# A change to a kernel

A Trainium2 kernel in raw Bass. Each change is traced through the code before it is run; then its result is given, and at the end why.

## The inputs

From the reference program:

~~~python
D_MODEL = 1024
BATCH = 1
SEQ = 1024
DEPTH = 1
HEAD_DIM = 64
NSA_HEADS = 8
NSA_KV_GROUPS = 2
CMP_BLOCK = 32
CMP_STRIDE = 16
CMP_HIDDEN = 256
SLC_BLOCK = 64
SLC_TOPK = 16
WINDOW = 512
FOX_HEADS = 4
DIFF_HEADS = 4
DIFF_QK_DIM = HEAD_DIM // 2
N_GROUPS = 4
EXPERTS_PER_GROUP = 8
N_EXPERTS = N_GROUPS * EXPERTS_PER_GROUP
TOPK_IN_GROUP = 2
D_EXPERT = 256
Q_BLOCK = 128
SLC_Q_BLOCK = 64
RMS_EPS = 1e-6
NEG_INF = -1e30
FORCE_SCORE = 1e4
NSA_Q = NSA_HEADS * HEAD_DIM
NSA_KV = NSA_KV_GROUPS * HEAD_DIM
NSA_GATE = NSA_HEADS * 3
FOX_W = FOX_HEADS * HEAD_DIM
DIFF_W = DIFF_HEADS * HEAD_DIM
MIX_WIDTH = NSA_Q + FOX_W + DIFF_W
IN_WIDTHS = (NSA_Q, NSA_KV, NSA_KV, NSA_KV, NSA_KV, NSA_KV, NSA_KV, NSA_GATE,
             FOX_W, FOX_W, FOX_W, FOX_HEADS, DIFF_W, DIFF_W, DIFF_W)
D_IN = sum(IN_WIDTHS)
kernel_name = "hybrid_nsa_fox_diff_hmoe"
_drawn_inputs = setup_inputs
def setup_inputs(seed: int = 0) -> dict:
    key = jax.random.key(seed)
    ks = jax.random.split(key, 24)
    L, D = DEPTH, D_MODEL
    def nrm(k, shape, fan_in):
        return jax.random.normal(k, shape, jnp.float32) * fan_in ** -0.5
    def small(k, shape, s):
        return s * jax.random.normal(k, shape, jnp.float32)
    return {
        'x': jax.random.normal(ks[0], (BATCH, SEQ, D), jnp.float32),
        'norm_attn': 1.0 + small(ks[1], (L, D), 0.02),
        'w_in': nrm(ks[2], (L, D, D_IN), D),
        'b_gate': small(ks[3], (L, NSA_GATE), 0.02),
        'b_fgt': 2.0 + 2.0 * jax.random.uniform(ks[4], (L, FOX_HEADS), jnp.float32),
        'cmp_k_pe': small(ks[5], (L, CMP_BLOCK, HEAD_DIM), 0.1),
        'cmp_k_w1': nrm(ks[6], (L, CMP_BLOCK * HEAD_DIM, CMP_HIDDEN), CMP_BLOCK * HEAD_DIM),
        'cmp_k_w2': nrm(ks[7], (L, CMP_HIDDEN, HEAD_DIM), CMP_HIDDEN),
        'cmp_v_pe': small(ks[8], (L, CMP_BLOCK, HEAD_DIM), 0.1),
        'cmp_v_w1': nrm(ks[9], (L, CMP_BLOCK * HEAD_DIM, CMP_HIDDEN), CMP_BLOCK * HEAD_DIM),
        'cmp_v_w2': nrm(ks[10], (L, CMP_HIDDEN, HEAD_DIM), CMP_HIDDEN),
        'diff_lambda': small(ks[11], (L, 4, DIFF_QK_DIM), 0.1),
        'diff_subln': 1.0 + small(ks[12], (L, HEAD_DIM), 0.02),
        'w_out': nrm(ks[13], (L, MIX_WIDTH, D), MIX_WIDTH),
        'norm_ffn': 1.0 + small(ks[14], (L, D), 0.02),
        'w_grp': nrm(ks[15], (L, D, N_GROUPS), D),
        'b_grp': small(ks[16], (L, N_GROUPS), 0.01),
        'w_exp': nrm(ks[17], (L, D, N_EXPERTS), D),
        'b_exp': small(ks[18], (L, N_EXPERTS), 0.01),
        'w_e_gate': nrm(ks[19], (L, N_EXPERTS, D, D_EXPERT), D),
        'w_e_up': nrm(ks[20], (L, N_EXPERTS, D, D_EXPERT), D),
        'w_e_down': nrm(ks[21], (L, N_EXPERTS, D_EXPERT, D), D_EXPERT),
        'norm_final': 1.0 + small(ks[22], (D,), 0.02),
    }
def setup_inputs(seed=0):
    import zlib
    import numpy as np
    out = dict(_drawn_inputs(seed))
    spreads = {}
    factors = {'b_gate': 26.283,
     'cmp_k_pe': 25.965,
     'diff_subln': 3.643,
     'b_grp': 19.354,
     'b_exp': 11.136,
     'norm_final': 7.982,
     'b_fgt': 3.186,
     'cmp_v_pe': 3.623,
     'norm_ffn': 3.685}
    for name, (base, spread) in spreads.items():
        noise = np.random.default_rng([zlib.crc32(name.encode()), seed]).standard_normal(out[name].shape)
        drawn = base * np.exp(spread * noise) if base else spread * noise
        out[name] = jnp.asarray(drawn.astype(out[name].dtype))
    for name, factor in factors.items():
        out[name] = (out[name] * factor).astype(out[name].dtype)
    return out
~~~

## The kernel

This version passes the check below. Parts that the changes do not touch are left out, as marked.

~~~python
import numpy as np
import concourse.bass as bass
from concourse import mybir
from contextlib import ExitStack
SEQ, D = 1024, 1024
P = 128
NT = SEQ // P
KC = D // P
HD = 64
VW = HD + 1
NSA_H, FOX_H, DIFF_H = 8, 4, 4
NCMP = 63
# ... lines 13 to 15 left out
NE, DE = 32, 256
CAP = 96
MAX_OVF = 2 * SEQ // (CAP + 1)
# ... lines 19 to 29 stand in the diff
GELU = 2 * (2 / np.pi) ** 0.5
MIN_ARG = -87.0
ROUND = 1.5 * 2.0 ** 23
# ... lines 33 to 39 stand in the diff
    _o += _w
CONSTS = _o
SMALL = COL["eps"][1]
class Unit:
    def __init__(self, kind, head, u=0):
# ... lines 45 to 49 left out
        lo = (lambda t: max(0, t - 4)) if kind == "Y" else (lambda t: 0)
# ... lines 51 to 117 left out
        self.bank, self.before, last = {}, {}, {}
# ... lines 119 to 148 left out
    def at(self, k):
        return self.base + k if isinstance(self.i, int) else self.i * self.per + (self.base + k)
# ... lines 151 to 153 left out
def program(nc, a, out):
    f32, f32r = mybir.dt.float32, mybir.dt.float32r
    u32, i32 = mybir.dt.uint32, mybir.dt.int32
    ALU, ACT, AX = mybir.AluOpType, mybir.ActivationFunctionType, mybir.AxisListType
    ts = bass.ts
    ctx = ExitStack()
    with ctx:
        BASE = 16512
        def at(name, shape, dt, off):
            return nc.alloc_sbuf_tensor_at(name, shape, dt, offset=BASE + off)
        place = [0]
        def small(name, shape, dt=f32):
            n = 4
            for s in shape[1:]:
                n *= s
            t = at(name, shape, dt, place[0])
            place[0] += (n + 31) // 32 * 32
            return t
        cst = small("cst", [P, CONSTS])
        def C(n, lo=0, hi=None):
            s, e = COL[n]
            return cst[:, s + lo:(e if hi is None else s + hi)]
# ... lines 176 to 189 left out
        r4 = small("r4", [P, 8])
        nlam = small("nlam", [P, 4])
        LG = small("LG", [P, NT, ROUT])
        w12 = small("w12", [P, 2, NT])
# ... lines 194 to 199 stand in the diff
        vcm = small("vcm", [HD, 2, VW])
        KB = 1024
        ZB = 21 * KB + 512
        assert place[0] <= ZB, place[0]
        ZC, ZD, ZE = ZB + 64 * KB, ZB + 89 * KB, ZB + 153 * KB
# ... lines 205 to 259 left out
        def ri(name, shape, dt=f32):
            n = 4
            for s in shape[1:]:
                n *= s
            t = at(name, shape, dt, ZC + _io[0])
            _io[0] += (n + 31) // 32 * 32
            return t
        slf, shi, slo = (ri(n, [P, 2, NT]) for n in ("slf", "shi", "slo"))
# ... lines 268 to 273 stand in the diff
        ej = ri("ej", [P, 1 + MAX_OVF])
        in_tile = ri("in_tile", [P, 2, NT, 3, OCOLS], f32r)
        assert _io[0] <= 16 * KB, _io[0]
        _io[0] = 16 * KB
        ra, rb, rc, el = (ri(n, [P, NT, NE]) for n in ("ra", "rb", "rc", "el"))
        onehot = ri("onehot", [P, 2, NT, NE])
        memb = ri("memb", [P, NT, NE], f32r)
        trisr, onesr = (ri(n, [P, P], f32r) for n in ("trisr", "onesr"))
# ... lines 282 to 287 stand in the diff
        YO = at("YO", [P, 2, D], f32, ZD + 56 * KB)
        XT = at("XT", [P, 2, KC, CAP], f32, ZB + 56 * KB)
        ge = at("ge", [P, 2 * CAP], f32, ZB + 62 * KB)
        gd = at("gd", [P, 2 * CAP], f32, ZB + 62 * KB + 8 * CAP)
        aTh = at("aTh", [P, 2, 2, CAP], f32r, ZE + 30 * KB)
        aTl = at("aTl", [P, 2, 2, CAP], f32r, ZE + 30 * KB + 16 * CAP)
        wdh = [at(f"wdh{p}", [P, 2, D], f32r, o) for p, o in enumerate((ZE, ZB + 24 * KB))]
        dead = (4 * COL["dist"][0] + 31) // 32 * 32
        wgu = [at(f"wgu{q}", [P, KC, 2 * DE], f32, o)
               for q, o in enumerate((ZE + 8 * KB, ZB, ZD, ZD + 24 * KB, ZB + 32 * KB, ZC))]
        WDN = (dead, ZB + 16 * KB, ZD + 16 * KB, ZD + 40 * KB, ZB + 48 * KB, ZC + 16 * KB)
# ... lines 299 to 305 stand in the diff
            for s in shape[1:]:
                n *= s
            t = at(name, shape, dt, _do[0])
# ... lines 309 to 311 left out
        wrow, wdc = late("wrow", [P, NTILES + 1]), late("wdc", [P, 1])
        whl = late("whl", [P, 2, 2, NT], f32r)
        junk3 = at("junk3", [P, D], f32, ZB + 60 * KB)
        PS = ctx.enter_context(nc.psum_tensor("PS", [P, 8, 512], f32))
        T_d = nc.dram_tensor("T_d", [2, 16, P, SEQ], f32).ap()
# ... lines 317 to 321 left out
        def sem(n):
            return ctx.enter_context(nc.semaphore(n))
# ... lines 324 to 350 left out
        dve_did = sem("dve_did")
        act_did = sem("act_did")
        pe_did = sem("pe_did")
# ... lines 354 to 379 left out
        wo_hi = sem("wo_hi")
# ... lines 381 to 397 left out
        we_in = [sem(f"we_in{q}") for q in range(RING)]
# ... lines 399 to 402 left out
        m_gu = sem("m_gu")
        m_cl = sem("m_cl")
        m_e = sem("m_e")
# ... lines 406 to 412 stand in the diff
        y_st = [sem(f"y_st{p}") for p in range(2)]
        ovf_pe = sem("ovf_pe")
# ... lines 415 to 438 left out
            def of(self, name):
                return self.names.index(name) + 1
# ... lines 441 to 450 left out
        DV = Events(dve_did, ["sub", "gl", "gc", "nz", "az", "u", "dm", "rd", "er", "g1", "g24", "gcv", "le", "mn", "lf"]
                    + [f"lb{t}" for t in range(NT)] + ["lamp0", "lamp1", "nlam", "cum"]
                    + [n + "k" for n in blk_d + gelu_d] + [n + "v" for n in blk_d] + ["dg0"]
                    + [n + "v" for n in gelu_d] + ["dg1", "dg2", "kc2k", "dg3", "dg4", "dg5", "dg6", "dg7"]
# ... lines 455 to 463 stand in the diff
                              "fx1", "fx2", "c1v", "fx3", "fx4", "fx5", "fx6", "fx7", "trisr", "onesr",
                              "rge", "re2"])
        PEV = Events(pe_did, ["cum", "hk", "trk", "hv", "fx0", "ok", "trv", "fx1", "fx2", "ov", "fx3", "fx4", "fx5",
                              "fx6", "fx7", "rank_a", "rank_b", "idt", "cnt", "wrow", "ido"])
# ... lines 468 to 473 left out
        def _(sp_):
# ... lines 475 to 499 left out
            def load_z(kv, g):
                for part, z in enumerate((zh, zl)):
                    src = T_d[part, G_KC + kv, g * HD:(g + 1) * HD, :]
# ... lines 503 to 594 left out
            def load_expert(e, q):
                sp_.dma_start(wgu[q][:], a["wgu"][e].rearrange("p (k n) -> p k n", k=KC)).then_inc(we_in[q], 16)
                sp_.dma_start(wdn[q][:], a["wdn"][e].rearrange("p (k n) -> p k n", k=2)).then_inc(we_in[q], 16)
# ... lines 598 to 610 left out
            for t in range(NT):
# ... lines 612 to 618 left out
                if t == 1:
                    sp_.dma_start(wgu[1][:], a["wgu"][TILE[1]].rearrange("p (k n) -> p k n", k=KC)).then_inc(we_in[1], 16)
                if t == 3:
                    sp_.dma_start(wdn[1][:], a["wdn"][TILE[1]].rearrange("p (k n) -> p k n", k=2)).then_inc(we_in[1], 16)
                if t + 1 == NT:
                    sp_.wait_ge(g_mm, 2 * NT)
                    sp_.dma_start(wgu[2][:], a["wgu"][TILE[2]].rearrange("p (k n) -> p k n", k=KC)).then_inc(we_in[2], 16)
                h2_store(t, p)
            sp_.dma_start(wdn[2][:], a["wdn"][TILE[2]].rearrange("p (k n) -> p k n", k=2)).then_inc(we_in[2], 16)
            sp_.dma_start(wdn[3][:], a["wdn"][TILE[3]].rearrange("p (k n) -> p k n", k=2)).then_inc(we_in[3], 16)
            sp_.wait_ge(xg_in[0], 16)
# ... lines 630 to 651 stand in the diff
                    sp_.dma_start(wdn[0][:], a["wdn"][eid].rearrange("p (k n) -> p k n", k=2)).then_inc(ovf_w, 16)
            for p in range(2):
                sp_.wait_ge(y_st[p], 16 * NB // 2)
            sp_.wait_ge(ovf_y, n_ovf + 1)
# ... lines 656 to 662 left out
        def _(pool):
# ... lines 664 to 666 left out
            def newton(col, w, n, count):
                y, v, z = (b[:, col:col + w] for b in (rstd, nv, nz))
                def did(ins, k):
                    ins.then_inc(rs_mid, 1)
                    pool.wait_ge(rs_mid, 4 * count + k)
# ... lines 672 to 775 left out
            pool.wait_ge(dve_did, DV.of("ids"))
            for p in range(2):
                pool.wait_ge(h_st[p], 16 * NT // 2)
            def gather(n):
# ... lines 780 to 785 stand in the diff
                    out=XG[0:CAP, p, :], out_offset=None, in_=h2_d,
                    in_offset=bass.IndirectOffsetOnAxis(ap=ids[0:CAP, col:col + 1], axis=0),
                    bounds_check=SEQ - 1, oob_is_err=False).then_inc(xg_in[p], 16)
            def scatter(n):
                p = n % 2
# ... lines 791 to 811 stand in the diff
                if n >= 4:
                    scatter(n - 4)
            for n in range(NB - 4, NB):
# ... lines 815 to 822 stand in the diff
                    nc.gpsimd.tensor_copy(out=wdc[0:CAP, 0:1], in_=wrow[0:CAP, bass.ds(j + NB, 1)])                      .then_inc(ovf_pool, 1)
                    pool.wait_ge(ovf_pool, 2 * j + 2)
                    apart(pool)
                    pool.indirect_dma_start(
                        out=XG[0:CAP, 0, :], out_offset=None, in_=h2_d,
                        in_offset=bass.IndirectOffsetOnAxis(ap=idc[0:CAP, 0:1], axis=0),
                        bounds_check=SEQ - 1, oob_is_err=False).then_inc(ovf_x, 16)
# ... lines 830 to 839 left out
        def _(act):
            def copy(o, i, **kw):
                return nc.scalar.activation(o, i, ACT.Identity, **kw)
# ... lines 843 to 881 left out
            def w_hi(g, p, k):
                act.wait_ge(w_in[p], k)
                copy(wth[:, p, :], wst[:, p, :]).then_inc(b_whi, 1)
            def t_hi(g, p, j):
                act.wait_ge(t_st[p], 32 * j + 1)
                for h in range(2):
                    act.wait_ge(b_mm, 2 * g + (h + 1))
                    apart(act)
                    nc.scalar.activation(thi[:, p, h * 512:(h + 1) * 512], PS[:, 2 * p + h, :], ACT.Identity,
                                         scale=cst[:, bass.ds(g + COL["scale"][0], 1)]).then_inc(b_hi, 1)
# ... lines 892 to 959 left out
            def exps(x, k):
# ... lines 961 to 967 left out
                if x.kind == "C":
                    ins = nc.scalar.activation(pt[0:HD, (n + 2) % 6, :], PS[0:HD, n % 3, :], ACT.Exp,
                                               scale=C("slopes", x.head, x.head + 1)[0:HD],
# ... lines 971 to 974 left out
                else:
                    h = x.head + (NSA_H if x.kind == "D" else 0)
                    w = 8 * h + j - 4 * c + 4
                    ins = nc.scalar.activation(pt[:, (n + 2) % 6, 0:nt * P], PS[:, n % 3, 0:nt * P], ACT.Exp,
                                               scale=C("slopes", h, h + 1), bias=C("kb", w, w + 1))
# ... lines 980 to 1019 left out
            act.wait_ge(dve_did, DV.of("gs"))
            AC.did("rge", nc.scalar.activation(el[:, :, 0:4], el[:, :, 0:4], ACT.Exp))
            act.wait_ge(dve_did, DV.of("md"))
# ... lines 1023 to 1028 left out
            def m_exp(n):
                act.wait_ge(m_cl, n + 1)
                nc.scalar.activation(ge[:], ge[:], ACT.Exp, scale=-1.0).then_inc(m_e, 1)
            def m_out(n):
                p = n % 2
                act.wait_ge(m_dn, n + 1)
                if n >= 2:
                    act.wait_ge(y_st[p], 16 * (n // 2))
# ... lines 1037 to 1057 stand in the diff
                m_exp(n)
                if n + 1 < NB:
# ... lines 1060 to 1070 stand in the diff
                    x_copy(0).then_inc(ovf_act, 1)
                    act.wait_ge(ovf_w, 32 * j + 32)
                    for c in range(2):
                        copy(wdh[0][:, c, :], wdn[0][:, c, :]).then_inc(ovf_act, 1)
                    act.wait_ge(ovf_dve, 11 * j + 2)
                    nc.scalar.activation(ge[:], ge[:], ACT.Exp, scale=-1.0).then_inc(ovf_act, 1)
                    act.wait_ge(ovf_pe, 3 * j + 3)
                    copy(YO[0:CAP, 0, 0:512], PS[0:CAP, 5, :], scale=wdc[0:CAP, 0:1]).then_inc(ovf_act, 1)
# ... lines 1079 to 1088 left out
        def _(dve):
# ... lines 1090 to 1144 left out
            D_ = lambda n, ins: DV.did(n, ins, dve)
# ... lines 1146 to 1202 left out
                D_("d1" + n, V_.tensor_scalar(out=gc[:], in0=gc[:], scalar1=1.0, scalar2=None, op0=ALU.add))
# ... lines 1204 to 1273 left out
                    ins = V_.scalar_tensor_tensor(out=sh[:, b, :], in0=mx[:, b, 0, :], scalar=-1.0, in1=C("qpos"),
                                                  op0=ALU.mult, op1=ALU.subtract)
# ... lines 1276 to 1423 left out
                D_("rb" + tag, V_.scalar_tensor_tensor(out=rb_, in0=one, scalar=-1e35, in1=el_, op0=ALU.mult,
                                                       op1=ALU.add))
# ... lines 1426 to 1431 left out
            rank = PS[:, 7, 0:NT * NE].rearrange("p (t e) -> p t e", e=NE)
# ... lines 1433 to 1479 left out
            dve.wait_ge(pe_did, PEV.of("idt"))
            D_("ids", V_.tensor_scalar(out=ids[0:CAP, 0:NE], in0=PS[0:CAP, 4, 0:NE], scalar1=float(SEQ), scalar2=None,
                                       op0=ALU.add))
# ... lines 1483 to 1490 left out
            for k in range(2):
                for h in range(2):
                    tt(f"oh_w{k}{h}", oh_w[:, k, :, h, :], onehot[:, k], bc(whl[:, h, k].bitcast(f32), NE), ALU.mult)
            D_("vz", V_.memset(vt[:], 0.0))
            dve.wait_ge(pe_did, PEV.of("cnt"))
            D_("cntb", V_.tensor_copy(out=cntb[:], in_=PS[:, 6, 0:NE]))
# ... lines 1497 to 1531 stand in the diff
                dve.wait_ge(m_tr, n + 3)
# ... lines 1533 to 1535 left out
            def m_gate(n):
                gate, up = halves(n % 2)
                dve.wait_ge(m_gu, n + 1)
                V_.tensor_scalar(out=ge[:], in0=gate, scalar1=MIN_ARG, scalar2=None, op0=ALU.max).then_inc(m_cl, 1)
# ... lines 1540 to 1544 left out
                if 1 <= n < NB - 1:
                    m_x(n + 1)
                chain(V_.tensor_tensor(out=gd[:], in0=gd[:], in1=gate, op=ALU.mult))
                hi, lo = (x[:, n % 2].rearrange("p c t -> p (c t)") for x in (aTh, aTl))
# ... lines 1549 to 1559 stand in the diff
                if n >= 2:
                    dve.wait_ge(y_st[p], 16 * (n // 2))
                col = TILE[n]
# ... lines 1563 to 1606 stand in the diff
                    hi, lo = (x[:, 0].rearrange("p c t -> p (c t)") for x in (aTh, aTl))
# ... lines 1608 to 1613 left out
                    V_.tensor_scalar(out=gd[:], in0=ge[:], scalar1=1.0, scalar2=None, op0=ALU.add).then_inc(ovf_dve, 1)
# ... lines 1615 to 1621 left out
                    V_.tensor_copy(out=hi, in_=gd[:]).then_inc(ovf_dve, 1)
                    dve.wait_ge(ovf_dve, 11 * j + 7)
                    V_.tensor_tensor(out=lo, in0=gd[:], in1=hi.bitcast(f32), op=ALU.subtract).then_inc(ovf_dve, 1)
                    for c in range(2):
                        V_.tensor_tensor(out=wdl[0][:, c, :], in0=wdn[0][:, c, :], in1=wdh[0][:, c, :].bitcast(f32),
                                         op=ALU.subtract).then_inc(ovf_dve, 1)
# ... lines 1628 to 1651 left out
        def _(pe_):
            mm, tp = nc.tensor.matmul, nc.tensor.transpose
# ... lines 1654 to 1902 left out
            def count_tokens(t0, t1, tag):
                pe_.wait_ge(act_did, AC.of("onesr"))
                pe_.wait_ge(dve_did, DV.of("memb" + tag))
                rank = PS[:, 7, 0:NT * NE]
# ... lines 1907 to 1946 left out
            def token_lists(t0, t1, tag):
                for k in range(2):
                    pe_.wait_ge(dve_did, DV.of(f"in_row{k}{tag}"))
# ... lines 1950 to 1959 left out
            for k in range(2):
                pe_.wait_ge(dve_did, DV.of(f"oh_w{k}1"))
# ... lines 1962 to 1965 left out
            PEV.did("wrow", ins)
            def overflow_ids():
                pe_.wait_ge(dve_did, DV.of("wrow"))
# ... lines 1969 to 1975 stand in the diff
            def x_transposes(p):
# ... lines 1977 to 1982 left out
            def up_product(p, q):
                for c in range(KC):
                    for f in range(4):
                        for h in range(2):
                            lo = f * P + h * HD
                            ins = mm(PS[h * HD:(h + 1) * HD, 2 + p, f * CAP:(f + 1) * CAP],
# ... lines 1989 to 2001 stand in the diff
                x_transposes(n % 2).then_inc(m_tr, 1)
# ... lines 2003 to 2033 stand in the diff
                    pe_.wait_ge(ovf_act, 5 * j + 1)
                    pe_.wait_ge(ovf_dve, 11 * j + 1)
                    pe_.wait_ge(ovf_w, 32 * j + 32)
                    up_product(0, 0).then_inc(ovf_pe, 1)
                    pe_.wait_ge(ovf_dve, 11 * j + 10)
                    down_product(0, 0).then_inc(ovf_pe, 1)
# ... lines 2040 to 2043 left out
def constants():
    c = np.zeros((P, CONSTS), np.float32)
    p = np.arange(P)[:, None]
    def put(name, v):
        s, e = COL[name]
        c[:, s:e] = np.broadcast_to(np.asarray(v, np.float32).reshape(-1, e - s) if np.ndim(v) else v, (P, e - s))
# ... lines 2050 to 2059 left out
    sc = np.ones((P, 16))
# ... lines 2061 to 2067 left out
    all_slopes = np.array([slope(h, NSA_H) for h in range(NSA_H)] + [slope(h, DIFF_H) for h in range(DIFF_H)])
    put("kb", (all_slopes[None, :, None] * (p[:, :, None] + P * (np.arange(8) - 6)[None, None])).reshape(P, 96))
    put("cb", (all_slopes[None, :NSA_H, None] * (16 * p[:, :, None] + 31 - 256 - 512 * np.arange(2)[None, None]))
        .reshape(P, 16))
# ... lines 2072 to 2077 stand in the diff
    put("ocol", NE + np.arange(OCOLS))
    put("rows", rank - (CAP - 1) / 2)
    put("thr", CAP * np.arange(1, NTHR + 1))
# ... lines 2081 to 2088 left out
    at, cols = 0, {}
# ... lines 2090 to 2125 left out
~~~

## The check

Each version is built for the chip and then run in the instruction-level simulator with its race detector on. The run must end, and the outputs must be finite and agree with the reference within bounds. A version can fail by a data race, a semaphore race, a deadlock, NaN or inf, wrong values, a read of memory that it has not written, or a refusal by the build. The simulator fills memory that was never written with NaN and refuses most reads of bytes that still belong to an earlier tile. The race detector takes semaphore waits and drains, with what follows from them, as order. Queue order serves between TensorE's matmuls and transposes, except in the row-tile case below; on another engine it does not order a compute instruction's write after an earlier compute instruction's read, whatever the distance. It also counts as data races, when nothing orders them, two engines on one PSUM bank and 32-partition quadrant, reads included; two matmuls from different row tiles of one tiling mode into one bank and quadrant; and two Pool instructions in which different Q7 cores both read or both write the same 16 partitions, the cores being counted from each operand's start partition. A wait on an engine's compute instruction covers its earlier compute instructions. Most reads of SBUF or PSUM bytes last written under another tensor's name are refused, padding included.

## Change 1, to the kernel above

~~~diff
--- before.py
+++ after.py
@@ -19,11 +19,19 @@
 SURE = 2
 NB = NE + SURE
 RING = 6
+EARLY = 8
+HOST = (16, 24)
 ORDER = [NE // 4 * (n % 4) + n // 4 for n in range(NE)]
-TILE = (*ORDER[:16], NE, *ORDER[16:24], NE + 1, *ORDER[24:])
+TILE = (*ORDER[:HOST[0]], NE, *ORDER[HOST[0]:HOST[1]], NE + 1, *ORDER[HOST[1]:])
+LABEL = [ORDER[h - 1] for h in HOST]
+LOAD = [n - sum(n >= h + k for k, h in enumerate(HOST)) for n in range(NB)]
+DONE = [NB - 1 - LOAD[::-1].index(l) for l in range(NE)]
+SLOT = [l % 5 if l < 13 else (5, 3, 4, 0, 1, 2)[(l - 13) % 6] for l in range(NE)]
+USE = [SLOT[:l + 1].count(SLOT[l]) for l in range(NE)]
+PREV = [max((k for k in range(l) if SLOT[k] == SLOT[l]), default=None) for l in range(NE)]
 NTHR = (SEQ - 1) // CAP
-NTILES = NE + MAX_OVF
-OCOLS = MAX_OVF + MAX_OVF % 2
+NTILES = NB + MAX_OVF
+OCOLS = SURE + MAX_OVF + (SURE + MAX_OVF) % 2
 ROUT = 36
 NGL = 28
 WN = (384, 412)
@@ -33,7 +41,7 @@
 G_KC, G_QN, G_QF, G_KS, G_KW, G_KF, G_QD, G_KD = 0, 2, 6, 8, 9, 10, 12, 14
 _CW = [("ident", P), ("scale", 16), ("eps", 1), ("dist", SEQ), ("distw", 640), ("distc", 512), ("tri", P), ("tris", P),
        ("fi4", 4), ("fi32", 32), ("tok", 8), ("thr", NTHR), ("ecap", 32), ("jj", MAX_OVF),
-       ("e31", 32), ("iota", CAP), ("rows", CAP), ("ocol", OCOLS), ("cvalid", 8), ("slopes", 12), ("kb", 96), ("cb", 16), ("qpos", 8)]
+       ("e31", 32), ("iota", CAP), ("rows", CAP), ("ocol", OCOLS), ("cvalid", 8), ("slopes", 12), ("kb", 96), ("cb", 16), ("qpos", 8), ("fie", 32)]
 COL, _o = {}, 0
 for _n, _w in _CW:
     COL[_n] = (_o, _o + _w)
@@ -194,6 +202,7 @@
         ids = small("ids", [P, NTILES + 1], u32)
         idc = small("idc", [P, 1], u32)
         info = small("info", [1, 1 + MAX_OVF], i32)
+        place_e = small("place_e", [1, NE], i32)
         tmpd = small("tmpd", [P, NT, 20])
         lf, lfb = small("lf", [P, NT, 4]), small("lfb", [P, NT, 4])
         kc1, kc2 = small("kc1", [P, 192], f32r), small("kc2", [P, 192], f32r)
@@ -268,6 +277,7 @@
         sel, oh_tok = ri("sel", [P, 2, NT, NE]), ri("oh_tok", [P, 2, NT, NE], f32r)
         cntb = ri("cntb", [P, NE])
         cmp7 = ri("cmp7", [P, NE, NTHR])
+        tops, hosts_ = ri("tops", [P, 8]), ri("hosts_", [P, 13, NE])
         vt = ri("vt", [P, 2, 16 + NE])
         eb = ri("eb", [P, NE])
         cj = ri("cj", [P, MAX_OVF, NE])
@@ -282,6 +292,8 @@
         s8 = ri("s8", [P, 8, NT])
         g4a, g4b = ri("g4a", [P, NT, 4]), ri("g4b", [P, NT, 4])
         assert _io[0] <= 25 * KB, _io[0]
+        moved = at("moved", [P, 4, 6, NE], f32, ZC + 3 * 8 * NT)
+        picked = at("picked", [P, 4, 6, NE], f32, ZC + 16 * KB)
         in_row = at("in_row", [P, 2, NT, CAP], f32r, ZE + 24 * KB)
         oh_w = at("oh_w", [P, 2, NT, 2, NE], f32r, ZE)
         XG = at("XG", [P, 2, D], f32, ZD + 48 * KB)
@@ -299,7 +311,7 @@
         wdn = [at(f"wdn{q}", [P, 2, D], f32, o) for q, o in enumerate(WDN)]
         wdl = [at(f"wdl{q}", [P, 2, D], f32r, o) for q, o in enumerate(WDN)]
         xf = at("xf", [P, NT, D], f32, ZD)
-        gfin = at("gfin", [P, D], f32, ZC)
+        gfin = at("gfin", [P, D], f32, ZD + 40 * KB)
         _do = [dead + 8 * D]
         def late(name, shape, dt=f32):
             n = 4
@@ -406,7 +418,6 @@
         m_act = sem("m_act")
         m_whi = sem("m_whi")
         m_wlo = sem("m_wlo")
-        m_plo = sem("m_plo")
         m_dn = sem("m_dn")
         m_y0 = sem("m_y0")
         m_y1 = sem("m_y1")
@@ -455,9 +466,13 @@
                     + [n + b for b in "01" for n in route_d] + [n + "a" for n in list_d]
                     + [n + "2" for n in route_d] + [n + "b" for n in list_d]
                     + ["gs", "md", "ids", "gsum", "den0", "den", "w1", "w2", "whi", "wlo", "oh_w00", "oh_w01", "oh_w10", "oh_w11",
-                       "vz", "cntb", "cmp", "v"]
+                       "vz", "cntb", "cmp", "v", "sc", "sca", "top0", "host0", "scb", "sc1", "top1", "host1",
+                       "pf0", "f0", "pf1", "f1", "d1", "c1", "c1a", "there", "d2", "c2", "c2b", "place_e", "w_hi", "wrow",
+                       "hosts", "rest", "restv", "vp"]
                     + [f"s{k}" for k in (1, 2, 4, 8, 16)]
-                    + ["exc", "eb", "ge", "geb", "rae", "rs", "p1", "w_hi", "wrow", "sl", "r", "shf", "shi", "slo",
+                    + ["eb", "idf", "moved", "id_by", "id_at", "idp", "w_by", "w_at", "wrp",
+                       "not_h", "z1a", "z1", "geb", "z2a", "z2", "z2c", "ge", "rae", "ge2", "rae2",
+                       "rs", "p1", "p2", "sl", "r", "shf", "shi", "slo",
                        "in_tile0", "in_tile1", "in_whi0", "in_wlo0", "in_tok0", "in_whi1", "in_wlo1", "in_tok1",
                        "ov_row0", "ov_row1", "cj", "ej", "ejc", "nov", "info", "ids_ov", "wo_hi", "wrow_ov"])
         AC = Events(act_did, ["eg", "ef", "ln", "lam", "sqk", "exk", "hTk", "sqv", "exv", "fx0", "c1k", "hTv",
@@ -630,22 +645,23 @@
             sp_.dma_start(wgu[3][:], a["wgu"][TILE[3]].rearrange("p (k n) -> p k n", k=KC)).then_inc(we_in[3], 16)
             sp_.wait_ge(h_lg, 8)
             load_expert(TILE[4], 4)
-            sp_.wait_ge(m_dn, 1)
-            load_expert(TILE[RING], 0)
-            sp_.wait_ge(dve_did, DV.of("wrow_ov"))
-            load_expert(TILE[5], 5)
-            for n in range(RING + 1, NB):
-                e = TILE[n]
-                if e >= NE:
-                    e = sp_.value_load(info[0:1, 1 + e - NE:2 + e - NE], min_val=0, max_val=NE - 1)
-                sp_.wait_ge(m_dn, n - RING + 1)
-                load_expert(e, n % RING)
-            sp_.wait_ge(m_dn, 30)
+            for l in range(5, NE):
+                if PREV[l] is None:
+                    sp_.wait_ge(dve_did, DV.of("wrow_ov"))
+                else:
+                    sp_.wait_ge(m_dn, DONE[PREV[l]] + 1)
+                e = ORDER[l]
+                if l >= EARLY:
+                    if l == EARLY:
+                        sp_.wait_ge(dve_did, DV.of("place_e"))
+                    e = sp_.value_load(place_e[0:1, e:e + 1], min_val=0, max_val=NE - 1)
+                load_expert(e, SLOT[l])
+            sp_.wait_ge(m_dn, DONE[NE - 1 - SLOT[::-1].index(3)] + 1)
             sp_.dma_start(gfin[:], a["g_fin"]).then_inc(gfin_in, 16)
-            n_ovf = sp_.value_load(info[0:1, 0:1], min_val=0, max_val=MAX_OVF - SURE)
-            with sp_.Fori(0, MAX_OVF - SURE) as j:
+            n_ovf = sp_.value_load(info[0:1, 0:1], min_val=0, max_val=MAX_OVF)
+            with sp_.Fori(0, MAX_OVF) as j:
                 with sp_.If(j < n_ovf):
-                    eid = sp_.value_load(info[0:1, bass.ds(j + 1 + SURE, 1)], min_val=0, max_val=NE - 1)
+                    eid = sp_.value_load(info[0:1, bass.ds(j + 1, 1)], min_val=0, max_val=NE - 1)
                     sp_.wait_ge(m_dn, NB)
                     sp_.wait_ge(ovf_y, j + 1)
                     sp_.dma_start(wgu[0][:], a["wgu"][eid].rearrange("p (k n) -> p k n", k=KC)).then_inc(ovf_w, 16)
@@ -780,6 +796,8 @@
                 p = n % 2
                 col = TILE[n]
                 pool.wait_ge(m_tr, n + 1)
+                if n == EARLY:
+                    pool.wait_ge(dve_did, DV.of("idp"))
                 if TILE[n] == NE:
                     pool.wait_ge(dve_did, DV.of("ids_ov"))
                 pool.indirect_dma_start(
@@ -791,21 +809,14 @@
                 col = TILE[n]
                 pool.wait_ge(m_y0, n + 2)
                 pool.wait_ge(m_y1, n + 2)
-                if TILE[n] >= NE or TILE[n - 1] >= NE:
+                if n >= 1:
                     pool.wait_ge(y_st[1 - p], 16 * ((n + 1) // 2))
                 pool.indirect_dma_start(
                     out=x2_d, out_offset=bass.IndirectOffsetOnAxis(ap=ids[0:CAP, col:col + 1], axis=0),
                     in_=YO[0:CAP, p, :], in_offset=None, bounds_check=SEQ - 1, oob_is_err=False,
                     compute_op=ALU.add).then_inc(y_st[p], 16)
-            def m_split_lo(n):
-                for c in range(2):
-                    pool.wait_ge(m_whi, 2 * n + c + 1)
-                    nc.gpsimd.tensor_tensor(out=wdl[n % RING][:, c, :], in0=wdn[n % RING][:, c, :],
-                                            in1=wdh[n % 2][:, c, :].bitcast(f32), op=ALU.subtract).then_inc(m_plo, 1)
             for n in range(NB):
                 gather(n)
-                if n in (2, 3):
-                    m_split_lo(n - 2)
                 if n == 4:
                     for p in range(2):
                         pool.wait_ge(x2_st[p], 16 * NT // 2)
@@ -815,8 +826,8 @@
                 scatter(n)
             for p in range(2):
                 pool.wait_ge(y_st[p], 16 * NB // 2)
-            n_ovf = pool.value_load(info[0:1, 0:1], min_val=0, max_val=MAX_OVF - SURE)
-            with pool.Fori(0, MAX_OVF - SURE) as j:
+            n_ovf = pool.value_load(info[0:1, 0:1], min_val=0, max_val=MAX_OVF)
+            with pool.Fori(0, MAX_OVF) as j:
                 with pool.If(j < n_ovf):
                     pool.wait_ge(ovf_y, j + 1)
                     nc.gpsimd.tensor_copy(out=idc[0:CAP, 0:1], in_=ids[0:CAP, bass.ds(j + NB, 1)]).then_inc(ovf_pool, 1)
@@ -1037,21 +1048,25 @@
                 col = TILE[n]
                 if n == 0:
                     act.wait_ge(dve_did, DV.of("wrow"))
+                if n == EARLY:
+                    act.wait_ge(dve_did, DV.of("wrp"))
                 if TILE[n] == NE:
                     act.wait_ge(dve_did, DV.of("wrow_ov"))
                 copy(YO[0:CAP, p, 0:512], PS[0:CAP, 5, :], scale=wrow[0:CAP, col:col + 1]).then_inc(m_y0, 1)
-            def m_split_hi(n):
-                act.wait_ge(we_in[n % RING], 32 * (n // RING + 1))
-                if n >= 2:
-                    act.wait_ge(m_dn, n - 1)
-                elif n == 1:
+                if n < NB - 1:
+                    copy(YO[0:CAP, p, 512:D], PS[0:CAP, 6, :], scale=wrow[0:CAP, col:col + 1]).then_inc(m_y1, 1)
+            def m_split_hi(l):
+                act.wait_ge(we_in[SLOT[l]], 32 * USE[l])
+                if l >= 2:
+                    act.wait_ge(m_dn, DONE[l - 2] + 1)
+                elif l == 1:
                     for p in range(2):
                         act.wait_ge(x2_st[p], 16 * NT // 2)
                     act.wait_ge(h_xg, 2 * NT)
                 else:
                     act.wait_ge(pe_did, PEV.of("wrow"))
                 for c in range(2):
-                    copy(wdh[n % 2][:, c, :], wdn[n % RING][:, c, :]).then_inc(m_whi, 1)
+                    copy(wdh[l % 2][:, c, :], wdn[SLOT[l]][:, c, :]).then_inc(m_whi, 1)
             m_x(0)
             m_split_hi(0)
             for n in range(NB):
@@ -1060,11 +1075,11 @@
                     m_x(n + 1)
                 if n:
                     m_out(n - 1)
-                if n + 1 < NB:
-                    m_split_hi(n + 1)
+                if n + 1 < NB and LOAD[n + 1] != LOAD[n]:
+                    m_split_hi(LOAD[n + 1])
             m_out(NB - 1)
-            n_ovf = act.value_load(info[0:1, 0:1], min_val=0, max_val=MAX_OVF - SURE)
-            with act.Fori(0, MAX_OVF - SURE) as j:
+            n_ovf = act.value_load(info[0:1, 0:1], min_val=0, max_val=MAX_OVF)
+            with act.Fori(0, MAX_OVF) as j:
                 with act.If(j < n_ovf):
                     act.wait_ge(y_st[0], 16 * NB // 2)
                     act.wait_ge(ovf_pe, 3 * j + 1)
@@ -1497,35 +1512,114 @@
             tt("cmp", cmp7[:], cntb[:].unsqueeze(2).broadcast_to([P, NE, NTHR]),
                C("thr").unsqueeze(1).broadcast_to([P, NE, NTHR]), ALU.is_gt)
             red("v", vt[:, 0, 16:], cmp7[:], ALU.add)
-            def overflow_tiles():
+            sc, host0, host1, pf = (hosts_[:, k] for k in range(4))
+            con1, con2, dv_, hosts = (hosts_[:, k] for k in range(4, 8))
+            rest, restv, not_h, z1, z2 = (hosts_[:, k] for k in range(8, 13))
+            top, f0, f1 = (tops[:, k:k + 1] for k in range(3))
+            fi32, col = C("fi32"), [slice(c, c + 1) for c in LABEL]
+            src = 5 % 2
+            inc = vt[:, src, 16:]
+            D1 = lambda n, o, i, op, x: D_(n, V_.tensor_scalar(out=o, in0=i, scalar1=x, scalar2=None, op0=op))
+            STT = lambda n, o, i, x, j, op0, op1: D_(n, V_.scalar_tensor_tensor(out=o, in0=i, scalar=x, in1=j, op0=op0,
+                                                                              op1=op1))
+            def choose_hosts():
+                STT("sc", sc, vt[:, 0, 16:], 1.0, C("fie"), ALU.min, ALU.mult)
+                D1("sca", sc[:, col[0]], sc[:, col[0]], ALU.add, 0.5)
+                red("top0", top, sc, ALU.max)
+                D1("host0", host0, sc, ALU.is_equal, top)
+                D1("scb", sc[:, col[1]], sc[:, col[1]], ALU.add, 0.75)
+                STT("sc1", sc, host0, -1000.0, sc, ALU.mult, ALU.add)
+                red("top1", top, sc, ALU.max)
+                D1("host1", host1, sc, ALU.is_equal, top)
+                tt("pf0", pf, host0, fi32, ALU.mult)
+                red("f0", f0, pf, ALU.add)
+                tt("pf1", pf, host1, fi32, ALU.mult)
+                red("f1", f1, pf, ALU.add)
+                STT("d1", dv_, fi32, float(NE - LABEL[0]), host0, ALU.subtract, ALU.mult)
+                tt("c1", con1, fi32, dv_, ALU.subtract)
+                D_("c1a", V_.tensor_copy(out=con1[:, col[0]], in_=f0))
+                D1("there", pf, con1, ALU.is_equal, f1)
+                STT("d2", dv_, con1, con1[:, col[1]], pf, ALU.subtract, ALU.mult)
+                tt("c2", con2, con1, dv_, ALU.subtract)
+                D_("c2b", V_.tensor_copy(out=con2[:, col[1]], in_=f1))
+                D_("place_e", V_.tensor_scalar(out=place_e[0:1, :], in0=con2[0:1, :], scalar1=-1.0, scalar2=float(NE),
+                                               op0=ALU.mult, op1=ALU.add))
+            def first_weights():
+                dve.wait_ge(pe_did, PEV.of("wrow"))
+                D_("w_hi", V_.tensor_copy(out=wrow[0:CAP, 0:NE], in_=PS[0:CAP, 4, 64:64 + NE]))
+                tt("wrow", wrow[0:CAP, 0:NE], wrow[0:CAP, 0:NE], PS[0:CAP, 4, 64 + NE:64 + 2 * NE], ALU.add)
+            def count_rest():
+                tt("hosts", hosts, host0, host1, ALU.add)
+                tt("rest", rest, vt[:, 0, 16:], hosts, ALU.subtract)
+                D1("restv", restv, rest, ALU.max, 0.0)
+                D_("vp", V_.tensor_copy(out=vt[:, 0, 16:], in_=restv))
+                for i, k in enumerate((1, 2, 4, 8, 16)):
+                    tt(f"s{k}", vt[:, (i + 1) % 2, 16:], vt[:, i % 2, 16:], vt[:, i % 2, 16 - k:16 + NE - k], ALU.add)
+                tt("eb", eb[:], inc, restv, ALU.subtract)
+            by_group = lambda x: x.rearrange("p (g e) -> p g e", g=4)
+            late_ = lambda x: by_group(x)[:, :, 2:8]
+            over_e = lambda x: x.unsqueeze(1).unsqueeze(1).broadcast_to([x.shape[0], 4, 6, NE])
+            def swap_ids():
+                D_("idf", V_.tensor_copy(out=dv_[0:CAP], in_=ids[0:CAP, 0:NE]))
+                tt("moved", moved[0:CAP], late_(con2[0:CAP]).unsqueeze(3).broadcast_to([CAP, 4, 6, NE]),
+                   over_e(fi32[0:CAP]), ALU.is_equal)
+                tt("id_by", picked[0:CAP], moved[0:CAP], over_e(dv_[0:CAP]), ALU.mult)
+                red("id_at", by_group(pf[0:CAP])[:, :, 0:6], picked[0:CAP], ALU.add)
+                D_("idp", V_.tensor_copy(out=late_(ids[0:CAP, 0:NE]), in_=by_group(pf[0:CAP])[:, :, 0:6]))
+            def swap_weights():
+                tt("w_by", picked[0:CAP], moved[0:CAP], over_e(wrow[0:CAP, 0:NE]), ALU.mult)
+                red("w_at", by_group(pf[0:CAP])[:, :, 0:6], picked[0:CAP], ALU.add)
+                D_("wrp", V_.tensor_copy(out=late_(wrow[0:CAP, 0:NE]), in_=by_group(pf[0:CAP])[:, :, 0:6]))
+            def overflow_places():
+                over_t = lambda x: x.unsqueeze(1).broadcast_to([P, NT, NE])
+                D_("not_h", V_.tensor_scalar(out=not_h, in0=hosts, scalar1=-1.0, scalar2=1.0, op0=ALU.mult, op1=ALU.add))
+                STT("z1a", z1, eb[:], float(SURE), not_h, ALU.add, ALU.mult)
+                tt("z1", z1, z1, host1, ALU.add)
+                STT("geb", z1, z1, float(CAP), C("e31"), ALU.mult, ALU.add)
+                tt("z2a", z2, eb[:], hosts, ALU.mult)
+                tt("z2", z2, z2, host0, ALU.add)
+                D1("z2c", z2, z2, ALU.mult, float(CAP))
+                D1("ge", rb[:], rank, ALU.is_ge, float(CAP))
+                tt("rae", rb[:], rb[:], over_t(z1), ALU.mult)
+                D1("ge2", rc[:], rank, ALU.is_ge, 2.0 * CAP)
+                tt("rae2", rc[:], rc[:], over_t(z2), ALU.mult)
+            def places():
+                tt("rs", ra[:], rank, C("ecap").unsqueeze(1).broadcast_to([P, NT, NE]), ALU.add)
+                tt("p1", ra[:], ra[:], rb[:], ALU.add)
+                tt("p2", ra[:], ra[:], rc[:], ALU.add)
+                tt("sl", sel[:], ra[:].unsqueeze(1).broadcast_to([P, 2, NT, NE]), onehot[:], ALU.mult)
+            def tiles_rows():
+                red("r", slf[:], sel[:], ALU.add)
+                D_("shf", V_.tensor_scalar(out=shi[:], in0=slf[:], scalar1=1.0 / CAP, scalar2=ROUND, op0=ALU.mult,
+                                           op1=ALU.add))
+                D1("shi", shi[:], shi[:], ALU.add, -ROUND)
+                STT("slo", slo[:], shi[:], -float(CAP), slf[:], ALU.mult, ALU.add)
+                for k in range(2):
+                    tt(f"in_tile{k}", in_tile[:, k, :, 0, :], bc(shi[:, k], OCOLS),
+                       C("ocol").unsqueeze(1).broadcast_to([P, NT, OCOLS]), ALU.is_equal)
+            def tile_columns(k):
                 eq = in_tile[:, :, :, 0, :]
-                for k in range(2):
-                    tt(f"in_tile{k}", eq[:, k], bc(shi[:, k], OCOLS),
-                       C("ocol").unsqueeze(1).broadcast_to([P, NT, OCOLS]), ALU.is_equal)
-                for k in range(2):
-                    for h, tag in enumerate(("in_whi", "in_wlo")):
-                        tt(f"{tag}{k}", in_tile[:, k, :, 1 + h, :], eq[:, k].bitcast(f32),
-                           bc(whl[:, h, k].bitcast(f32), OCOLS), ALU.mult)
-                    tt(f"in_tok{k}", eq[:, k], eq[:, k].bitcast(f32), bc(C("tok"), OCOLS), ALU.mult)
+                for h, tag in enumerate(("in_whi", "in_wlo")):
+                    tt(f"{tag}{k}", in_tile[:, k, :, 1 + h, :], eq[:, k].bitcast(f32),
+                       bc(whl[:, h, k].bitcast(f32), OCOLS), ALU.mult)
+                tt(f"in_tok{k}", eq[:, k], eq[:, k].bitcast(f32), bc(C("tok"), OCOLS), ALU.mult)
             def overflow_rows():
                 for k in range(2):
                     tt(f"ov_row{k}", in_row[:, k], bc(slo[:, k], CAP),
                        C("rows").unsqueeze(1).broadcast_to([P, NT, CAP]), ALU.is_equal)
+            def overflow_experts():
                 tt("cj", cj[:], inc.unsqueeze(1).broadcast_to([P, MAX_OVF, NE]),
                    C("jj").unsqueeze(2).broadcast_to([P, MAX_OVF, NE]), ALU.is_le)
                 red("ej", ej[:, 1:], cj[:], ALU.add)
-                D_("ejc", V_.tensor_scalar(out=ej[:, 1:], in0=ej[:, 1:], scalar1=float(NE - 1), scalar2=None,
-                                           op0=ALU.min))
-                D_("nov", V_.tensor_scalar(out=ej[:, 0:1], in0=inc[:, NE - 1:NE], scalar1=-float(SURE), scalar2=0.0,
-                                           op0=ALU.add, op1=ALU.max))
+                D1("ejc", ej[:, 1:], ej[:, 1:], ALU.min, float(NE - 1))
+                D_("nov", V_.tensor_copy(out=ej[:, 0:1], in_=inc[:, NE - 1:NE]))
                 D_("info", V_.tensor_copy(out=info[0:1, :], in_=ej[0:1, :]))
             def overflow_ids():
                 dve.wait_ge(pe_did, PEV.of("ido"))
-                D_("ids_ov", V_.tensor_scalar(out=ids[0:CAP, NE:NTILES], in0=PS[0:CAP, 4, 0:MAX_OVF],
-                                              scalar1=float(SEQ), scalar2=None, op0=ALU.add))
-                D_("wo_hi", V_.tensor_copy(out=wrow[0:CAP, NE:NTILES], in_=PS[0:CAP, 4, OCOLS:OCOLS + MAX_OVF]))
-                tt("wrow_ov", wrow[0:CAP, NE:NTILES], wrow[0:CAP, NE:NTILES],
-                   PS[0:CAP, 4, 2 * OCOLS:2 * OCOLS + MAX_OVF], ALU.add)
+                po = PS[0:CAP, 4, 128:128 + 3 * OCOLS].rearrange("p (h n) -> p h n", h=3)[:, :, 0:NTILES - NE]
+                D1("ids_ov", ids[0:CAP, NE:NTILES], po[:, 0], ALU.add, float(SEQ))
+                D_("wo_hi", V_.tensor_copy(out=wrow[0:CAP, NE:NTILES], in_=po[:, 1]))
+                tt("wrow_ov", wrow[0:CAP, NE:NTILES], wrow[0:CAP, NE:NTILES], po[:, 2], ALU.add)
             def x_copy(p):
                 return V_.tensor_copy(out=XT[:, p, 4:8, :].rearrange("p k t -> p (k t)"), in_=PS[:, 1, 0:4 * CAP])
             def m_x(n):
@@ -1549,11 +1643,11 @@
                 chain(V_.tensor_tensor(out=gd[:], in0=gd[:], in1=up, op=ALU.mult))
                 chain(V_.tensor_copy(out=hi, in_=gd[:]))
                 V_.tensor_tensor(out=lo, in0=gd[:], in1=hi.bitcast(f32), op=ALU.subtract).then_inc(m_act, 1)
-            def m_split_lo(n):
+            def m_split_lo(l):
                 for c in range(2):
-                    dve.wait_ge(m_whi, 2 * n + c + 1)
-                    V_.tensor_tensor(out=wdl[n % RING][:, c, :], in0=wdn[n % RING][:, c, :],
-                                     in1=wdh[n % 2][:, c, :].bitcast(f32), op=ALU.subtract).then_inc(m_wlo, 1)
+                    dve.wait_ge(m_whi, 2 * l + c + 1)
+                    V_.tensor_tensor(out=wdl[SLOT[l]][:, c, :], in0=wdn[SLOT[l]][:, c, :],
+                                     in1=wdh[l % 2][:, c, :].bitcast(f32), op=ALU.subtract).then_inc(m_wlo, 1)
             def m_out(n):
                 p = n % 2
                 dve.wait_ge(m_dn, n + 1)
@@ -1563,44 +1657,36 @@
                 V_.tensor_scalar(out=YO[0:CAP, p, 512:D], in0=PS[0:CAP, 6, :], scalar1=wrow[0:CAP, col:col + 1],
                                  scalar2=None, op0=ALU.mult).then_inc(m_y1, 1)
             m_x(0)
-            src = 0
-            for k in (1, 2, 4, 8, 16):
-                tt(f"s{k}", vt[:, 1 - src, 16:], vt[:, src, 16:], vt[:, src, 16 - k:16 + NE - k], ALU.add)
-                src = 1 - src
-            inc = vt[:, src, 16:]
-            red("exc", eb[:], cmp7[:], ALU.add)
-            tt("eb", eb[:], inc, eb[:], ALU.subtract)
-            D_("ge", V_.tensor_scalar(out=rb[:], in0=rank, scalar1=float(CAP), scalar2=None, op0=ALU.is_ge))
-            D_("geb", V_.scalar_tensor_tensor(out=rc[:, 0, :], in0=eb[:], scalar=float(CAP), in1=C("e31"),
-                                              op0=ALU.mult, op1=ALU.add))
-            tt("rae", rb[:], rb[:], rc[:, 0, :].unsqueeze(1).broadcast_to([P, NT, NE]), ALU.mult)
-            tt("rs", ra[:], rank, C("ecap").unsqueeze(1).broadcast_to([P, NT, NE]), ALU.add)
-            tt("p1", ra[:], ra[:], rb[:], ALU.add)
-            dve.wait_ge(pe_did, PEV.of("wrow"))
-            D_("w_hi", V_.tensor_copy(out=wrow[0:CAP, 0:NE], in_=PS[0:CAP, 4, 64:64 + NE]))
-            tt("wrow", wrow[0:CAP, 0:NE], wrow[0:CAP, 0:NE], PS[0:CAP, 4, 64 + NE:64 + 2 * NE], ALU.add)
-            tt("sl", sel[:], ra[:].unsqueeze(1).broadcast_to([P, 2, NT, NE]), onehot[:], ALU.mult)
-            red("r", slf[:], sel[:], ALU.add)
-            D_("shf", V_.tensor_scalar(out=shi[:], in0=slf[:], scalar1=1.0 / CAP, scalar2=ROUND, op0=ALU.mult,
-                                       op1=ALU.add))
-            D_("shi", V_.tensor_scalar(out=shi[:], in0=shi[:], scalar1=-ROUND, scalar2=None, op0=ALU.add))
-            D_("slo", V_.scalar_tensor_tensor(out=slo[:], in0=shi[:], scalar=-float(CAP), in1=slf[:],
-                                              op0=ALU.mult, op1=ALU.add))
+            choose_hosts()
+            first_weights()
+            count_rest()
             for n in range(NB):
                 m_gate(n)
                 if n == 0:
-                    overflow_tiles()
-                if n:
-                    m_out(n - 1)
+                    m_split_lo(0)
+                if n + 1 < NB and LOAD[n + 1] != LOAD[n]:
+                    m_split_lo(LOAD[n + 1])
                 if n == 1:
+                    swap_ids()
+                if n == 2:
+                    swap_weights()
+                if n == 3:
+                    overflow_places()
+                if n == 4:
+                    places()
+                if n == 5:
+                    tiles_rows()
+                if n in (6, 7):
+                    tile_columns(n - 6)
+                if n == 8:
                     overflow_rows()
-                if n == 2:
+                if n == 9:
+                    overflow_experts()
+                if n == 10:
                     overflow_ids()
-                if 1 <= n < NB - 1:
-                    m_split_lo(n + 1)
             m_out(NB - 1)
-            n_ovf = dve.value_load(info[0:1, 0:1], min_val=0, max_val=MAX_OVF - SURE)
-            with dve.Fori(0, MAX_OVF - SURE) as j:
+            n_ovf = dve.value_load(info[0:1, 0:1], min_val=0, max_val=MAX_OVF)
+            with dve.Fori(0, MAX_OVF) as j:
                 with dve.If(j < n_ovf):
                     dve.wait_ge(y_st[0], 16 * NB // 2)
                     gate, up = halves(0)
@@ -1969,7 +2055,7 @@
                 for k in range(2):
                     pe_.wait_ge(dve_did, DV.of(f"ov_row{k}"))
                     for t in range(NT):
-                        ins = mm(PS[0:CAP, 4, 0:3 * OCOLS], in_row[:, k, t, :],
+                        ins = mm(PS[0:CAP, 4, 128:128 + 3 * OCOLS], in_row[:, k, t, :],
                                  in_tile[:, k, t].rearrange("p h n -> p (h n)"),
                                  start=(k == 0 and t == 0), stop=(k == 1 and t == NT - 1))
                 PEV.did("ido", ins)
@@ -1989,13 +2075,14 @@
                                      wgu[q][:, c, lo:lo + HD], XT[:, p, c, :],
                                      start=(c == 0 and f == 0), stop=(c == KC - 1), skip_group_check=True)
                 return ins
-            def down_product(p, q):
+            def down_product(p, l):
+                hi, lo = wdh[l % 2], wdl[SLOT[l]]
                 for h in range(2):
                     cols = slice(h * 512, (h + 1) * 512)
                     for c in range(2):
-                        for x, w in ((aTh, wdh[p]), (aTl, wdh[p]), (aTh, wdl[q])):
+                        for x, w in ((aTh, hi), (aTl, hi), (aTh, lo)):
                             ins = mm(PS[0:CAP, 5 + h, :], x[:, p, c, :], w[:, c, cols],
-                                     start=(c == 0 and x is aTh and w is wdh[p]), stop=(c == 1 and w is wdl[q]))
+                                     start=(c == 0 and x is aTh and w is hi), stop=(c == 1 and w is lo))
                 return ins
             def m_transposes(n):
                 pe_.wait_ge(xg_in[n % 2], 16 * (n // 2 + 1))
@@ -2003,31 +2090,29 @@
             def m_up(n):
                 pe_.wait_ge(m_x0, n + 1)
                 pe_.wait_ge(m_x1, n + 1)
-                pe_.wait_ge(we_in[n % RING], 32 * (n // RING + 1))
-                up_product(n % 2, n % RING).then_inc(m_gu, 1)
+                l = LOAD[n]
+                pe_.wait_ge(we_in[SLOT[l]], 32 * USE[l])
+                up_product(n % 2, SLOT[l]).then_inc(m_gu, 1)
             def m_down(n):
                 pe_.wait_ge(m_act, n + 1)
-                if n < 2:
-                    pe_.wait_ge(m_plo, 2 * n + 2)
-                else:
-                    pe_.wait_ge(m_wlo, 2 * n - 2)
+                pe_.wait_ge(m_wlo, 2 * LOAD[n] + 2)
                 pe_.wait_ge(m_y0, n + 1)
                 pe_.wait_ge(m_y1, n + 1)
-                down_product(n % 2, n % RING).then_inc(m_dn, 1)
+                down_product(n % 2, LOAD[n]).then_inc(m_dn, 1)
             m_transposes(0)
             for n in range(NB):
                 m_up(n)
                 if n + 1 < NB:
                     m_transposes(n + 1)
-                if n == 2:
+                if n == 9:
                     overflow_ids()
                 if n:
                     m_down(n - 1)
             m_down(NB - 1)
             pe_.wait_ge(m_y0, NB + 1)
             pe_.wait_ge(m_y1, NB + 1)
-            n_ovf = pe_.value_load(info[0:1, 0:1], min_val=0, max_val=MAX_OVF - SURE)
-            with pe_.Fori(0, MAX_OVF - SURE) as j:
+            n_ovf = pe_.value_load(info[0:1, 0:1], min_val=0, max_val=MAX_OVF)
+            with pe_.Fori(0, MAX_OVF) as j:
                 with pe_.If(j < n_ovf):
                     pe_.wait_ge(ovf_x, 16 * j + 16)
                     x_transposes(0).then_inc(ovf_pe, 1)
@@ -2072,6 +2157,7 @@
     put("qpos", p + P * (np.arange(NT) % 4)[None] - 256)
     put("fi4", 4 - np.arange(4))
     put("fi32", NE - np.arange(NE))
+    put("fie", np.where([e in ORDER[EARLY:] for e in range(NE)], NE - np.arange(NE), 0))
     put("tok", p + P * np.arange(8)[None] - SEQ)
     rank = np.arange(CAP) // 6 + 16 * (np.arange(CAP) % 6)
     put("iota", rank)
~~~

### Trace

1. Hunks in order.
 - Constants: EARLY, HOST, LABEL, LOAD, DONE, SLOT, USE, PREV are new. NTILES goes 53 to 55 and OCOLS 22 to 24. A constant `fie` is added.
 - SBUF: `place_e`, `tops`, `hosts_`, and overlays `moved` and `picked`. `gfin` moves to ZD+40K.
 - Semaphores: `m_plo` is removed and the DV names are reordered.
 - SP: loads go by l, with expert ids from `place_e`.
 - Pool: gather waits `idp` at n=8, scatters serialize, the split is dropped.
 - ACT: `m_out` takes both halves except for the last tile. The split goes by load.
 - DVE: host choice before the tile loop, then id and weight permutation and new overflow places, spread over n=1..10.
 - PE: overflow ids go to bank 4 columns 128..199 at n=9. The down product goes by load.
 - The overflow loops run to MAX_OVF=21.

2. Tables. ORDER starts 0,8,16,24,1,9,17,25. TILE[16]=32 and TILE[25]=33. LABEL=[ORDER[15],ORDER[23]]=[27,29]. LOAD[15]=LOAD[16]=15 and LOAD[24]=LOAD[25]=23. LOAD[33]=31. DONE[15]=16 and DONE[23]=25. Each host tile therefore repeats the weights of the tile before it.

3. Space. The first ZC part in bytes: 192+2048+2048+128+1280+32+1664+384+128+2688+96+4608 = 15296, within 16384. `wrow` was 54 words and is now 56, both padded to 224, so the late region is unchanged. The small region grows by 128 (`cst`, 3070 to 3104 columns) plus 128 (`place_e`). Its total is not printed.

4. Event order. The issue order is `choose_hosts`, `first_weights`, `count_rest`, `swap_ids`, `swap_weights`, `overflow_places`, `places`, `tiles_rows`, `tile_columns(0)`, `tile_columns(1)`, `overflow_rows`, `overflow_experts`, `overflow_ids`. Against the list: sc..place_e, w_hi, wrow, hosts..vp, s1..s16, eb, idf..idp, w_by..wrp, not_h..rae2, rs..sl, r..in_tile1, the columns, ov_row, cj..info, ids_ov..wrow_ov. They agree.

5. Can host choice tie or pick twice?
 - With no late overflow, `sc[27]`=0.5 is the only maximum and host0=27. Then `sc[29]`=0.75 gives host1=29.
 - If only 29 overflows, host0=29 (3 beats 0.5). 29 then drops by 1000 and host1=27 by 0.5. Here f0=3 and f1=5.
 - In that case con1 puts 5 at place 29 and 3 at place 27. `there` marks place 29 and d2 is 0. con2 is a permutation.
 - Other values are distinct integers. No tie arises.

6. Overflow tile arithmetic. The old sum sends rank in [96,192) to tile 32+eb.
 - A non-host has z1=eb+2, so tile 34+eb = NB+eb.
 - host0 has z1=0, so tile 32. host1 has z1=1, so tile 33.
 - A third tile of host0 sits at 33+z2 with z2=eb+1, so 34+eb. host1: 34+z2 with z2=eb, the same formula.
 - `restv` removes the hosted tile from the prefix sum. After five steps the sum stands in `vt[:, 1]`, and `src = 5 % 2` is 1. The overflow loop reads `j + NB` and `info[j+1]`, which agrees. Column 54 at j=20 lies within 55.

7. Does `moved` or `picked` destroy live data? `moved` covers ZC+192..3264, that is `sel` and half of `oh_tok`. `oh_tok` was read by PE up to `idt`, which DVE awaited before `ids`. `picked` covers `ra`, `rb`, `rc`. These are fully rewritten at n=3 and 4 before being read, and `sel` by `sl` at n=4. `moved` is read at n=1 and n=2 only. No read under a stale name remains.

8. `ids` and `wrow` against other engines. `idp` and `wrp` write columns with e%8≥2. Tiles 0..7 read e%8 of 0 or 1, disjoint bytes. `gather(8)` waits `idp`, and ACT `m_out(8)` waits `wrp`. Columns from 32 up are first read at n=16 behind `ids_ov` and `wrow_ov`. Scatters come behind those gathers on Pool, and their weighted data behind `m_y0`/`m_y1`.

9. PSUM. DVE now reads `rank` in bank 7 as late as n=4. The printed loop uses banks 1, 2, 3, 5 and 6, and bank 4 for ids. The lines of `x_transposes` are left out, but the printed consumer takes bank 1. In bank 4, PE writes columns 128..199 after `wrow` and `ov_row0`, past DVE's reads of columns 64..127. The first matmul has `start`; by the Trainium skill's PSUM page this clears bits of the bank and not data. DVE reads after `ido`. `po` takes 23 of 24 columns for each of token, hi and lo, in the order of `in_tile`.

10. Is `m_y1` a semaphore race, with ACT and DVE both incrementing? ACT's first increment follows `m_dn`≥1, and PE gave that after `m_y1`≥1. DVE's last follows `m_dn`≥34, and PE gave that after `m_y1`≥34, so all of ACT's are in. Each value has one source.

11. DVE lost its per-tile wait on `m_dn`. Can it overwrite `aTh[n%2]` before down(n-2) has read it? `m_gate(n)` waits `m_gu` n+1. On PE, up(n) follows `m_down(n-2)`, and matmuls complete in program order (the Trainium skill's TensorE page). At n=16, where no split intervenes, up(16) still follows down(14). Closed.

12. Weight splits. For l=16 ACT runs at n=16 and writes `wdh[0]` after `m_dn`≥15. Tile 16 uses `wdh[1]`. l=17 waits DONE[15]+1=17, which `m_out(16)` already needed. PE waits `m_wlo` 2l+2, and DVE now makes every increment, including l=0 and 1. `m_whi` is read as 2l+c+1, two increments per load. In the printed lines all `m_plo` waits are gone.

13. Slots. l=5..12 use 0,1,2,3,4,0,1,2, waiting `m_dn` 1..8. l=13 is the first in slot 5 (ZC) and waits `wrow_ov`, past DVE's and PE's last reads of the route buffers. l=14 uses slot 3, PREV 8, `m_dn` 9. l=19 uses slot 5, PREV 13. l=31 uses slot 5. Each reused slot waits for PE's last product, which follows both split reads. `we_in` targets 32*USE match two DMAs per load.

14. `gfin` at ZD+40K lies on `wdn[3]`. The last load of slot 3 is l=26, DONE=28, so the wait is `m_dn`≥29. `xf` ends at ZD+32K and `XG` starts at ZD+48K. Clear.

15. Deadlock? PE at n=9 waits `ov_row1`, made by DVE after gate(8) and split_lo(9). That needs ACT `m_out(7)`, whose down(7) was issued in PE's n=8. DVE at n=10 waits `ido`, issued in PE's n=9 before up(10). SP at l=13 waits n=10's work, which needs loads no later than 11. At n=0 DVE waits for ACT's split_hi(1), behind `x2_st` and `h_xg`, which DVE's loop does not feed in printed lines. No cycle.

16. Scatter. A swapped expert may share tokens with its neighbour tile. For n≥1 the wait is `y_st[1-p]` ≥ 16*((n+1)//2): n=1 gives 16, n=2 gives 16, n=33 gives 272. That is exactly scatter n-1, so the lost-add hazard of accumulating DMAs in the Trainium skill's DMA page is met.

17. Operands. `moved` has three free dims like the existing `sl`. Pointer scalars `top`, `f1`, `con1[:, col]` are [P,1] fp32, all starting at partition 0. SP now makes 24 `value_load`s before the overflow ones, and whether registers suffice cannot be read from these lines.

18. Weighing. No printed line gives a fault. The riskiest new access is DVE's unguarded write of `aTh` at host tile 16, closed by `dve.wait_ge(m_gu, n + 1)` and PE order. What remains open is the small region's total and SP registers, both build matters. The forecast is a pass.

Verdict before the run: it passes the check (chance of passing: 77 in 100).

### Result

The version passed the check. It also gave the right result on a Trainium2 chip.

## Why change 1 passed

A near version deadlocked:

~~~text
DeadlockException: Deadlock detected!
simulate(): machine quiescent with 44 timeline(s) still parked — deadlock:
  core 0 I-15763: parked on SemWait { wait: SyncWait { sync_type: semaphore, id: 201, ant_name: Some("we_in5"), wait_mode: sem_ge_imm, wait_value: Some(32), wait_reg: None }, receive_overhead_ns: 29 }
  core 0 I-2321: parked on SemWait { wait: SyncWait { sync_type: semaphore, id: 204, ant_name: Some("m_tr"), wait_mode: sem_ge_imm, wait_value: Some(13), wait_reg: None }, receive_overhead_ns: 8 }
[cut]
~~~

From that version to this one:

~~~diff
--- before.py
+++ after.py
@@ -27,5 +27,5 @@
 LOAD = [n - sum(n >= h + k for k, h in enumerate(HOST)) for n in range(NB)]
 DONE = [NB - 1 - LOAD[::-1].index(l) for l in range(NE)]
-SLOT = [0, 1, 2, 3, 4] + [(0, 1, 2, 3, 5, 4)[l % 6] for l in range(NE - 5)]
+SLOT = [l % 5 if l < 13 else (5, 3, 4, 0, 1, 2)[(l - 13) % 6] for l in range(NE)]
 USE = [SLOT[:l + 1].count(SLOT[l]) for l in range(NE)]
 PREV = [max((k for k in range(l) if SLOT[k] == SLOT[l]), default=None) for l in range(NE)]
@@ -312,5 +312,5 @@
         wdl = [at(f"wdl{q}", [P, 2, D], f32r, o) for q, o in enumerate(WDN)]
         xf = at("xf", [P, NT, D], f32, ZD)
-        gfin = at("gfin", [P, D], f32, ZC)
+        gfin = at("gfin", [P, D], f32, ZD + 40 * KB)
         _do = [dead + 8 * D]
         def late(name, shape, dt=f32):
@@ -657,5 +657,5 @@
                     e = sp_.value_load(place_e[0:1, e:e + 1], min_val=0, max_val=NE - 1)
                 load_expert(e, SLOT[l])
-            sp_.wait_ge(m_dn, DONE[NE - 1 - SLOT[::-1].index(5)] + 1)
+            sp_.wait_ge(m_dn, DONE[NE - 1 - SLOT[::-1].index(3)] + 1)
             sp_.dma_start(gfin[:], a["g_fin"]).then_inc(gfin_in, 16)
             n_ovf = sp_.value_load(info[0:1, 0:1], min_val=0, max_val=MAX_OVF)
~~~

The place most likely to break is the first load into slot 5. Slot 5 lies on the routing buffers at ZC, so SP holds that load with `sp_.wait_ge(dve_did, DV.of("wrow_ov"))`, and DVE makes `wrow_ov` only at n=10. With `l % 5 if l < 13`, the first slot-5 load is l=13. Its weights are first needed by the split at n=12 and by up(13), both after n=10.

In the near version `(0, 1, 2, 3, 5, 4)[l % 6]` gives l=9 slot 5. ACT's `m_split_hi(9)` at n=8 and PE's `m_up(9)` then both wait for `we_in5` ≥ 32, the value in the message. DVE's `m_split_lo(9)` at n=8 waits for ACT's split, ahead of `overflow_rows()`, and PE's `overflow_ids()` stands behind up(9). So `wrow_ov` never comes and SP never loads. The parked `m_tr` ≥ 13 fits: `dve.wait_ge(m_tr, n + 3)` at n=10 and the gather's `n + 1` at n=12 both give 13. Transposes(10) follow up(9), so neither could pass; DVE, held in `m_split_lo(9)`, does not reach its own, so the parked wait is most likely Pool's `gather(12)`, though the message names no engine.

The rule comes from the code: a load gated on `wrow_ov` must not be needed before n=10's work is done. The `gfin` lines play no part in the deadlock; `gfin` alone at ZC was not run.

The trace in hindsight. The forecast was right. Steps 13 and 15 decided it: l=13 is the first in slot 5, and "needs loads no later than 11" is exactly what the near version broke with l=9. One false step: step 5 says "Other values are distinct integers"; experts without overflow and all those in `ORDER[:EARLY]` have value 0, so zeros repeat. The two label places, at least 0.5 and 0.75, keep the maximum unique all the same. The build's acceptance settles the doubts of steps 3 and 17, the small region's total and SP's registers. Steps 7, 9 and 10 rest partly on left-out lines (the reads before `idt`, the other bank of the transposes, the first `m_y1` increment).

To carry over. When a ring of weight slots is remapped and one slot lies over buffers freed by a late event, find the first load that uses it. Check that every engine producing that event gets there before it waits for that load.
